# A change to a kernel

A Trainium2 kernel in raw Bass. Each change is traced through the code before it is run; then its result is given, and at the end why.

## The inputs

From the reference program:

~~~python
D_MODEL = 1024
BATCH = 1
SEQ = 1024
DEPTH = 2
MIX_WIDTH = D_MODEL
A_WIDTH = MIX_WIDTH // 2
B_WIDTH = MIX_WIDTH - A_WIDTH
A_HEADS = 8
A_HEAD_DIM = A_WIDTH // A_HEADS
B_HEADS = 8
CHUNK = 128
CONV_WIDTH = 3
IN_COLS = 2 * A_WIDTH + 3 * B_WIDTH
POOL_WINDOWS = (2, 4, 8, 16)
POOL_GROUPS = len(POOL_WINDOWS)
POOL_GROUP_DIM = D_MODEL // POOL_GROUPS
N_GROUPS = 4
EXPERTS_PER_GROUP = 8
N_EXPERTS = N_GROUPS * EXPERTS_PER_GROUP
TOP_K = 2
D_EXPERT = D_MODEL // 2
DISPATCH_BLOCK = 128
EPS = 1e-6
N_EVEN = (DEPTH + 1) // 2
N_ODD = DEPTH // 2
kernel_name = "hybrid_sgu_conv_pool_hmoe_adaln"
_drawn_inputs = setup_inputs
def setup_inputs(seed: int = 0) -> dict:
    key = jax.random.key(seed)
    ks = jax.random.split(key, 24)
    D = D_MODEL
    def nrm(k, shape, scale):
        return jax.random.normal(k, shape, jnp.float32) * scale
    gate_offset = jnp.concatenate([jnp.zeros((2 * D,), jnp.float32), jnp.ones((D,), jnp.float32),
                                   jnp.zeros((2 * D,), jnp.float32), jnp.ones((D,), jnp.float32)])
    return {
        "x": nrm(ks[0], (BATCH, SEQ, D), 1.0),
        "c": nrm(ks[1], (BATCH, D), 1.0),
        "w_ada": nrm(ks[2], (DEPTH, D, 6 * D), 0.25 * D ** -0.5),
        "b_ada": nrm(ks[3], (DEPTH, 6 * D), 0.02) + gate_offset,
        "norm_mix_g": 1.0 + nrm(ks[4], (DEPTH, D), 0.02),
        "norm_ffn_g": 1.0 + nrm(ks[5], (DEPTH, D), 0.02),
        "w_in_even": nrm(ks[6], (N_EVEN, D, IN_COLS), D ** -0.5),
        "sgu_norm_g": 1.0 + nrm(ks[7], (N_EVEN, A_WIDTH), 0.02),
        "w_spatial": nrm(ks[8], (N_EVEN, A_HEADS, CHUNK, CHUNK), CHUNK ** -0.5),
        "b_spatial": 1.0 + nrm(ks[9], (N_EVEN, A_HEADS, CHUNK), 0.02),
        "conv_w": nrm(ks[10], (N_EVEN, CONV_WIDTH, B_WIDTH), CONV_WIDTH ** -0.5),
        "w_out_even": nrm(ks[11], (N_EVEN, MIX_WIDTH, D), MIX_WIDTH ** -0.5),
        "w_pool": nrm(ks[12], (N_ODD, POOL_GROUPS, POOL_GROUP_DIM, POOL_GROUP_DIM), POOL_GROUP_DIM ** -0.5),
        "pool_scale": 1.0 + nrm(ks[13], (N_ODD, D), 0.02),
        "w_group_router": nrm(ks[14], (DEPTH, D, N_GROUPS), D ** -0.5),
        "b_group_router": nrm(ks[15], (DEPTH, N_GROUPS), 0.01),
        "w_expert_router": nrm(ks[16], (DEPTH, D, N_EXPERTS), D ** -0.5),
        "b_expert_router": nrm(ks[17], (DEPTH, N_EXPERTS), 0.01),
        "moe_w_gate": nrm(ks[18], (DEPTH, N_EXPERTS, D, D_EXPERT), D ** -0.5),
        "moe_w_up": nrm(ks[19], (DEPTH, N_EXPERTS, D, D_EXPERT), D ** -0.5),
        "moe_w_down": nrm(ks[20], (DEPTH, N_EXPERTS, D_EXPERT, D), D_EXPERT ** -0.5),
        "final_norm_g": 1.0 + nrm(ks[21], (D,), 0.02),
    }
def setup_inputs(seed=0):
    import zlib
    import numpy as np
    out = dict(_drawn_inputs(seed))
    spreads = {}
    factors = {'sgu_norm_g': 8.575,
     'pool_scale': 10.155,
     'b_group_router': 26.301,
     'b_expert_router': 11.318,
     'final_norm_g': 7.581,
     'norm_ffn_g': 3.132,
     'b_spatial': 4.304}
    for name, (base, spread) in spreads.items():
        noise = np.random.default_rng([zlib.crc32(name.encode()), seed]).standard_normal(out[name].shape)
        drawn = base * np.exp(spread * noise) if base else spread * noise
        out[name] = __import__('jax').numpy.asarray(drawn.astype(out[name].dtype))
    for name, factor in factors.items():
        out[name] = (out[name] * factor).astype(out[name].dtype)
    return out
~~~

## The kernel

This version passes the check below. Parts that the changes do not touch are left out, as marked.

~~~python
import concourse.bass as bass
from concourse import mybir
from contextlib import ExitStack
class Chain:
    def __init__(self, engine, sem):
        self.engine, self.sem, self.count, self.index = engine, sem, 0, None
    def value(self):
        return self.count if self.index is None else self.index * self.per + self.count
    def link(self, ins):
        self.count += 1
        ins.then_inc(self.sem, 1)
        self.engine.wait_ge(self.sem, self.value())
    def enter(self, index, per):
        self.index, self.per, self.start = index, per, self.count
    def leave(self, trips):
        assert self.count - self.start == self.per, (self.count - self.start, self.per)
        self.count, self.index = self.start + trips * self.per, None
def hybrid_trunk(nc, x, c, w_ada, b_ada, norm_mix_g, norm_ffn_g, w_in_even, sgu_norm_g, w_spatial,
# ... lines 19 to 23 left out
    P = 128
    S, D = x.shape[1], x.shape[2]
    NT, KD = S // P, D // P
    LAYERS = w_ada.shape[0]
    A = D // 2
    KA = A // P
    HEADS = w_spatial.shape[1]
    HD = A // HEADS
# ... lines 32 to 47 left out
    CH = 512
    HALF = D // 2
    assert NT == KD == 8 and LAYERS == 2 and P == w_spatial.shape[2] and CH == FE == A
    NMOD = 6
    SH_M, SC_M, G_M, SH_F, SC_F, G_F = range(NMOD)
# ... lines 53 to 65 left out
    mod_dram = [nc.dram_tensor(f"mod_rows{l}", [NMOD, D], F32, kind="Internal").ap() for l in range(LAYERS)]
    ctx = ExitStack()
    with ctx:
        KB = 1024
        base = (nc.sbuf_base + 31) // 32 * 32
        X0 = base
        W0 = X0 + 32 * KB
        Z0 = W0 + 96 * KB
        H0 = Z0 + 16 * KB
        G0 = H0 + 32 * KB
        T0 = G0 + 8 * KB
# ... lines 77 to 79 left out
        def at(name, shape, off, dt=F32):
            return nc.alloc_sbuf_tensor_at(name, shape, dt, offset=off)
        def small(name, shape, dt=F32):
            n = 4
            for s in shape[1:]:
                n *= s
            off = cursor[0]
            cursor[0] = (off + n + 31) // 32 * 32
            assert cursor[0] <= END, (name, cursor[0], END)
            return at(name, shape, off, dt)
        xr = at("x_rows", [P, NT, D], X0)
        SLOT = 16 * KB
        SA, SB_, SC, SD, SE, SF = [W0 + i * SLOT for i in range(6)]
# ... lines 93 to 96 left out
        gate_x = at("extra_gate_w", [P, KD, FE], SE)
        up_x = at("extra_up_w", [P, KD, FE], SF)
# ... lines 99 to 117 stand in the diff
        RING, HRING = 4, 2
        HI0 = SF + 8 * KB
        piece = [at(f"in_w{q}", [P, KD, P], SC + 4 * q * KB) for q in range(RING)]
        piece_lo = [at(f"in_w_low{q}", [P, KD, P], SC + 4 * q * KB, F32R) for q in range(RING)]
        piece_hi = [at(f"in_w_high{q}", [P, KD, P], HI0 + 4 * q * KB, F32R) for q in range(HRING)]
        PIECES = 4 * KA
# ... lines 124 to 175 left out
        grow = [at(f"gain_row{s}", [P, D], G0 + 4 * KB * s) for s in range(2)]
# ... lines 177 to 201 left out
        seen = routing("hots_up_to", [P, NE, NT], BF16)
# ... lines 203 to 219 left out
        cmp_t = at("block_compare", [1, XW, NE], T0 + 8 * KB)
        eid_f = at("extra_expert_f", [1, XB + 2], T0 + 10 * KB)
        ident = small("ident", [P, P])
        ones = small("ones", [P, P])
# ... lines 224 to 233 stand in the diff
        r_b = [small(f"router_b{l}", [P, NR]) for l in range(LAYERS)]
        a_pos = small("a_position", [P, NT, 2])
        a_exp = small("a_expert", [P, NT, 2])
        gates = small("gates", [P, NT, 2])
        nblk = at("more_blocks", [P, NE], T0 + 11 * KB + 128)
# ... lines 239 to 255 left out
        slot_gate = small("slot_gate", [P, NBLK])
        tok = small("token", [P, NBLK], U32)
        idx_g = small("extra_gather_index", [P, 1], U32)
        idx_s = small("extra_scatter_index", [P, 1], U32)
        gate_c = small("extra_gate", [P, 1])
# ... lines 261 to 283 stand in the diff
        piece_loaded = [sem(f"piece_loaded{q}") for q in range(RING)]
        v_loaded = sem("v_loaded")
# ... lines 286 to 291 stand in the diff
        unit_high, unit_low, unit_done = sem("unit_high"), sem("unit_low"), sem("unit_done")
        consts = sem("consts")
        bands_ready, pool_scaled = sem("bands_ready"), sem("pool_scaled")
        dve_chain, act_chain, pool_chain = sem("dve_chain"), sem("act_chain"), sem("pool_chain")
        vec_T, vec_ready, c_exp_ready = sem("vec_T"), sem("vec_ready"), sem("c_exp_ready")
        acc_init = sem("acc_init")
        cond0_used, cond_used = sem("cond0_used"), sem("cond_used")
        acc0_ready, acc_ready, part_summed = sem("acc0_ready"), sem("acc_ready"), sem("part_summed")
        mod_cols0, mod_ready0 = sem("mod_cols0"), sem("mod_ready0")
# ... lines 301 to 307 stand in the diff
        ws_T, ws_kept, ws_masked = sem("ws_T"), sem("ws_kept"), sem("ws_masked")
# ... lines 309 to 334 left out
        out_ready, out_stored = sem("out_ready"), sem("out_stored")
# ... lines 336 to 343 stand in the diff
            return PIECES + 3 + q
        def mix_high(t):
            return PIECES + 2 + (KD + t if t else 0)
        def mix_low(t):
            return PIECES + 2 + t
# ... lines 349 to 354 left out
        def load_piece(queue, w):
            at_col = col["cbux"[w // KA]] * A + w % KA * P
            queue.dma_start(piece[w % RING][:, :, :], inv[:, :, at_col:at_col + P])\
                 .then_inc(piece_loaded[w % RING], 16)
        @block.sync
# ... lines 360 to 366 stand in the diff
            sp.wait_ge(acc_init, 1)
            sp.dma_start(acc0[0:1, :], b_ada[0:1, 0:2 * D]).then_inc(cond0_loaded[0], 16)
            ada0 = w_ada[0].rearrange("(k p) n -> p k n", p=P)
# ... lines 370 to 373 left out
                sp.dma_start(cond0[q][:, :, :], ada0[:, 2 * q:2 * q + 2, D:2 * D]).then_inc(cond0_loaded[q], 16)
# ... lines 375 to 391 stand in the diff
                sp.dma_start(r_w[l][:, :, NG:NR],
                             w_expert_router[l].rearrange("(p k) n -> p k n", p=P)).then_inc(const_loaded, 16)
# ... lines 394 to 402 stand in the diff
                q = (h % 2) * HD
                sp.dma_start(bsp[q:q + HD, h // 2, :], b_spatial[0, h].partition_broadcast(HD))\
                  .then_inc(sgu_loaded, 16)
            sp.wait_ge(proj_done, 8 * KA)
            sp.wait_ge(conv_done, 1)
# ... lines 408 to 415 stand in the diff
                sp.dma_start(xr[:, 2 * i:2 * i + 2, :], xv[:, 2 * i:2 * i + 2, :]).then_inc(x_loaded[i], 16)
            def load_unit(i):
# ... lines 418 to 421 left out
                if kind[0] == "D":
                    src = moe_w_down[l, e].rearrange("(p h k) d -> h p (k d)", p=P, h=2)
                else:
                    src = (moe_w_gate if kind[0] == "G" else moe_w_up)[l, e].rearrange("(p h k) f -> h p (k f)", p=P, h=2)
                sp.dma_start(raw[i % SLOTS][:, :], src[h]).then_inc(unit_loaded[i % SLOTS], 16)
# ... lines 427 to 455 left out
            sp.dma_start(grow[0][:, :], mod_dram[1][G_M].partition_broadcast(P)).then_inc(rows1_loaded, 16)
# ... lines 457 to 460 left out
            for dst, src in ((a1b, SC_M), (b1b, SH_M)):
                sp.dma_start(dst[:, :], mod_dram[1][src].partition_broadcast(P)).then_inc(rows1_loaded, 16)
            for dst, src in ((a_ffn[1], SC_F), (b_ffn[1], SH_F)):
                sp.dma_start(dst[:, :], mod_dram[1][src].partition_broadcast(P)).then_inc(ffn1_loaded, 16)
# ... lines 465 to 467 left out
            for t in range(NT):
                load_y(0, t)
                if t == YB - 1:
                    sp.dma_start(grow[1][:, :], mod_dram[1][G_F].partition_broadcast(P)).then_inc(gain1_loaded, 16)
# ... lines 472 to 474 left out
            sp.dma_start(grow[0][:, :], final_norm_g.partition_broadcast(P)).then_inc(final_loaded, 16)
# ... lines 476 to 484 left out
        def _(pool):
# ... lines 486 to 488 left out
            def note(ins, chain=pool_chain):
                made[0] += 1
                ins.then_inc(chain, 1)
            def settle():
                pool.wait_ge(pool_chain, made[0])
# ... lines 494 to 505 left out
            note(g.iota(row_id[:, :], [[1, P]], base=0, channel_multiplier=0, allow_small_or_imprecise_dtypes=True))
            settle()
            note(g.affine_select(out=ident[:, :], in_=ident[:, :], compare_op=ALU.not_equal, fill=1.0,
                                 base=0, pattern=[[-1, P]], channel_multiplier=1))
            note(g.affine_select(out=lower[:, :], in_=lower[:, :], compare_op=ALU.is_ge, fill=0.0,
# ... lines 511 to 530 stand in the diff
            pool.wait_ge(ws_kept, 1)
# ... lines 532 to 537 left out
            def tile_low(t):
                pool.wait_ge(w_high, mix_high(t))
                for part in range(2):
                    half = slice(part * KA, (part + 1) * KA)
                    last = g.tensor_tensor(mix_lo(t)[:, half, :], mix_tile(part, t),
                                           mix_hi(t)[:, half, :].bitcast(F32), ALU.subtract)
                last.then_inc(w_low, 1)
# ... lines 545 to 576 left out
            def gather_rows(l, index, dst, done):
                g.sem_inc(transfers, 1)
                g.indirect_dma_start(out=dst[:, :], out_offset=None, in_=xn_dram[l],
                                     in_offset=bass.IndirectOffsetOnAxis(ap=index, axis=0),
                                     bounds_check=last_token, oob_is_err=False).then_inc(done, 16)
            def scatter_rows(l, index, src, done):
                g.sem_inc(transfers, 1)
                g.indirect_dma_start(out=y_dram[l],
                                     out_offset=bass.IndirectOffsetOnAxis(ap=index, axis=0),
                                     in_=src[:, :], in_offset=None,
                                     bounds_check=last_assignment, oob_is_err=False).then_inc(done, 16)
# ... lines 588 to 633 left out
        def _(act):
            a = nc.scalar
# ... lines 636 to 643 stand in the diff
            for t in range(NT):
                act.wait_ge(x_loaded[t // 2], 16)
                ch.link(a.activation(hT[:, t, :], xr[:, t, :], ACT.Square, accum_out=ss[:, X_IN, t:t + 1]))
            root(X_IN, 0, NT).then_inc(x_ss, 1)
            act.wait_ge(x_rstd, 1)
            for t in range(NT):
                a.activation(xr[:, t, :], xr[:, t, :], ACT.Copy, scale=rstd[:, X_IN, t:t + 1]).then_inc(x_normed, 1)
            for t in range(NT):
                act.wait_ge(x_T, t + 1)
                src = PT if t % 2 == 0 else PA[1]
                a.activation(hT[:, :, t * P:(t + 1) * P], src.rearrange("p (k q) -> p k q", q=P), ACT.Copy)\
                 .then_inc(x_T_kept, 1)
            act.wait_ge(x_T_kept, NT)
# ... lines 657 to 712 stand in the diff
                if l == 0 and t == 0:
# ... lines 714 to 729 left out
            def tile_high(t):
# ... lines 731 to 735 left out
                last.then_inc(w_high, 1)
            def weight_high(q):
                a.activation(out_hi[:, q, :], out_w[q], ACT.Copy).then_inc(w_high, 1)
            for k in range(NT):
# ... lines 740 to 745 left out
                a.activation(v_sq[:, :], BANK[k % 2], ACT.Square).then_inc(v_sq_done, 1)
# ... lines 747 to 751 left out
                a.activation(vsd[:, :], vss[:, :], ACT.Sqrt, bias=eps[:, :], scale=1.0 / HD).then_inc(v_rs_half, 1)
# ... lines 753 to 760 left out
            def part_high(n, kind):
# ... lines 762 to 766 left out
                a.activation(high[k][:, :], raw[i % SLOTS][:, :], ACT.Copy).then_inc(unit_high, 1)
# ... lines 768 to 782 left out
            def moe(l):
# ... lines 784 to 810 left out
                with act.If(count > 0):
                    with act.Fori(0, XB) as j:
                        with act.If(j < count):
# ... lines 814 to 816 left out
                            a.activation(sig[:, :], BANK[0], ACT.Silu).then_inc(m["act"], 1)
# ... lines 818 to 852 left out
        def _(dve):
# ... lines 854 to 856 left out
            ch.link(v.reciprocal(inv_count[:, :], inv_count[:, :]))
# ... lines 858 to 866 stand in the diff
                    if j == 0 and q == 1:
                        dve.wait_ge(x_ss, 1)
                        v.reciprocal(rstd[:, X_IN, :], sd[:, X_IN, :]).then_inc(x_rstd, 1)
                    dve.wait_ge(cond0_loaded[q], 16 * j + (16 if q else 32))
                    for i in range(2):
                        ch.link(v.scalar_tensor_tensor(out=part, in0=cond0[q][:, i, :],
                                                       scalar=c_act[:, 2 * q + i:2 * q + i + 1],
# ... lines 874 to 920 stand in the diff
                    ch.link(v.scalar_tensor_tensor(out=conv_t[:, back:], in0=zT[:, m, 0:S - back],
                                                   scalar=conv_col(2 - back, m), in1=conv_t[:, back:],
# ... lines 923 to 929 stand in the diff
                    dve.wait_ge(proj_done, u + 1)
                    part = zT[:, m, half * CH:(half + 1) * CH]
                    v.tensor_tensor(part, BANK[u % 4], part, ALU.mult).then_inc(z_kept, 1)
                dve.wait_ge(z_kept, 2 * m + 2)
                conv(m)
            v.sem_inc(conv_done, 1)
            def v_norm(t):
                dve.wait_ge(v_sq_done, t + 1)
                v.tensor_reduce(out=vss[:, :], in_=v_sq[:, :].rearrange("p (h d) -> p h d", d=HD),
                                axis=AX.X, op=ALU.add).then_inc(v_ms_ready, 1)
# ... lines 940 to 943 left out
                dst = v_n[t % 2][:, :].rearrange("p (h d) -> p h d", d=HD)
                ch.link(v.tensor_tensor(dst, BANK[t % 2].rearrange("p (h d) -> p h d", d=HD),
                                        bc(vrs[:, :].unsqueeze(2), [P, HEADS, HD]), ALU.mult))
                v.tensor_tensor(v_n[t % 2][:, :], v_n[t % 2][:, :], gv[:, :], ALU.mult).then_inc(v_ready, 1)
            def spatial_gate(t):
                dve.wait_ge(sgu_done, t + 1)
                ch.link(v.tensor_tensor(gated[:, :], PM, bsp[:, :, :].rearrange("p m q -> p (m q)"), ALU.add))
                u = yaT[:, :, t * P:(t + 1) * P]
                v.tensor_tensor(u, u, gated[:, :].rearrange("p (m q) -> p m q", q=P), ALU.mult).then_inc(ya_ready, 1)
# ... lines 953 to 959 stand in the diff
                ch.link(v.tensor_tensor(res_t[:, :], PA[1 - t % 2], grow[0][:, :], ALU.mult))
                v.tensor_tensor(xr[:, t, :], xr[:, t, :], res_t[:, :], ALU.add).then_inc(x_mixed, 1)
            def entry_rows(l, t):
# ... lines 963 to 969 left out
                v.tensor_tensor(xn[t % 2][:, :], tmp_row[l][:, :], b_ffn[l][:, :], ALU.add).then_inc(xn_ready, 1)
            dve.wait_ge(sgu_loaded, 16 * (1 + HEADS))
            for k in range(NT + 1):
                if k < NT:
                    v_norm(k)
                if k == NT:
                    for q in range(KD):
                        dve.wait_ge(w_high, out_high(q))
# ... lines 978 to 1136 left out
            def moe(l):
# ... lines 1138 to 1182 left out
                with dve.If(count > 0):
# ... lines 1184 to 1188 left out
                    with dve.Fori(0, XB) as j:
                        with dve.If(j < count):
# ... lines 1191 to 1199 left out
                            v.scalar_tensor_tensor(out=y_o[1][:, :], in0=PA[1], scalar=gate_c[:, :],
                                                   in1=grow[1][:, :], op0=ALU.mult, op1=ALU.mult).then_inc(m["dve"], 1)
            def combine(l, t):
                dve.wait_ge(y_in_loaded[t % YB], 16 * ((l * NT + t) // YB + 1))
                ch.link(v.tensor_tensor(xr[:, t, :], xr[:, t, :], y_in[t % YB][:, 0, :], ALU.add))
                v.tensor_tensor(xr[:, t, :], xr[:, t, :], y_in[t % YB][:, 1, :], ALU.add).then_inc(combined, 1)
            moe(0)
            dve.wait_ge(rows1_loaded, 16 * 3)
            for k in range(NT + 3):
                if k < NT:
                    combine(0, k)
                if 0 <= k - 1 < NT:
# ... lines 1212 to 1219 left out
                    v.tensor_tensor(h_r[t % 2][:, :], h_r[t % 2][:, :], b1b[:, :], ALU.add).then_inc(h_ready, 1)
                if 0 <= k - 3:
                    entry_rows(1, k - 3)
                if 0 <= k - 2 < NT:
                    t = k - 2
                    dve.wait_ge(mixed1_done, t + 1)
                    v.tensor_tensor(xr[:, t, :], xr[:, t, :], PA[1], ALU.add).then_inc(x_mixed1, 1)
            moe(1)
            dve.wait_ge(final_loaded, 16)
            for k in range(NT + 1):
                if k < NT:
                    combine(1, k)
                if k >= 1:
# ... lines 1233 to 1235 left out
                    v.scalar_tensor_tensor(out=xr[:, t, :], in0=xr[:, t, :], scalar=rstd[:, N_FINAL, t:t + 1],
                                           in1=grow[0][:, :], op0=ALU.mult, op1=ALU.mult).then_inc(out_ready, 1)
        @block.tensor
        def _(pe):
            mm = nc.tensor.matmul
            def rows_to_columns(dst, src):
                for k in range(KD):
                    last = nc.tensor.transpose(dst[:, k * P:(k + 1) * P], src[:, k * P:(k + 1) * P], ident[:, :])
                return last
            def strided_to_columns(dst, src):
                by_k = src[:, :].rearrange("p (q k) -> p k q", k=KD)
                for k in range(KD):
# ... lines 1248 to 1254 stand in the diff
                if t >= 2:
                    pe.wait_ge(x_T_kept, t - 1)
# ... lines 1257 to 1263 left out
            for m in range(2):
# ... lines 1265 to 1307 stand in the diff
            def entry_T(l, t):
# ... lines 1309 to 1330 left out
            pe.wait_ge(w_low, PIECES + 1)
            pe.wait_ge(z_kept, 2 * KA)
# ... lines 1333 to 1345 left out
            for k in range(NT + 2):
                if k < NT:
                    pe.wait_ge(w_low, mix_low(k))
                    if k >= 2:
                        pe.wait_ge(x_mixed, k - 1)
                    for i in range(2 * KD):
                        half, q = (i % 2, i // 2) if k == 0 else (i // KD, i % KD)
                        if k == 0 and half == 0:
                            pe.wait_ge(out_low, q + 1)
                        dst, cols = PA[1 - k % 2][:, half * CH:(half + 1) * CH], slice(half * CH, (half + 1) * CH)
# ... lines 1356 to 1374 left out
            def gate_unit(n, kind):
                i, k = AT[n, kind], KINDS.index(kind)
                dst, h = BANK[0 if kind[0] == "G" else 1], int(kind[1])
# ... lines 1378 to 1528 left out
~~~

## The check

Each version is built for the chip and then run in the instruction-level simulator with its race detector on. The run must end, and the outputs must be finite and agree with the reference within bounds. A version can fail by a data race, a semaphore race, a deadlock, NaN or inf, wrong values, a read of memory that it has not written, or a refusal by the build. The simulator fills memory that was never written with NaN and refuses most reads of bytes that still belong to an earlier tile.

## Change 1, to the kernel above

~~~diff
--- before.py
+++ after.py
@@ -99,19 +99,15 @@
         down_x = at("extra_down_w", [P, KF, D], Z0)
         acc0 = at("cond_acc0", [P, 2 * D], SF)
         cond0 = [at(f"cond0_w{q}", [P, 2, D], SD + q * 8 * KB) for q in range(4)]
-        acc = [at(f"cond_acc{q}", [P, D], X0 + 4 * q * KB) for q in range(2)]
-        bias = [at(f"cond_bias{q}", [P, D], X0 + (8 + 4 * q) * KB) for q in range(2)]
-        CONDS = 4
-        cond = [at(f"cond_w{q}", [P, D], X0 + (16 + 4 * q) * KB) for q in range(CONDS)]
-        gain_in = at("gain_row_in", [1, D], T0 + 8 * KB)
-        row_kept = at("mod_row", [1, D], T0 + 4 * KB)
-        PARTS = [(0, m) for m in range(2, NMOD)] + [(1, m) for m in range(NMOD)]
-        N0 = NMOD - 2
-        GAIN_OF = {(0, SC_F): (norm_ffn_g[0:1, :], 1.0), (1, SC_M): (norm_mix_g[1:2, :], 1.0),
-                   (1, G_M): (pool_scale[0:1, :], 0.0), (1, SC_F): (norm_ffn_g[1:2, :], 1.0)}
-        GAINED = [n for n, q in enumerate(PARTS) if q in GAIN_OF]
-        STORED = [n for n, q in enumerate(PARTS) if q not in ((0, G_M), (0, G_F))]
-        PART_BEHIND = {4 + 9 * n // 4: n for n in range(len(PARTS))}
+        QUADS = [(0, 2, 4), (1, 0, 4), (1, 4, 2)]
+        PLUS_ONE = (SC_F - 2, SC_M, SC_F - 4)
+        GAINS = [(0, SC_F - 2, norm_ffn_g[0:1, :]), (1, SC_M, norm_mix_g[1:2, :]), (1, G_M, pool_scale[0:1, :]),
+                 (2, SC_F - 4, norm_ffn_g[1:2, :])]
+        QUAD_BEHIND = {13: 0, 21: 1, 24: 2}
+        acc = [at(f"cond_acc{q}", [P, D], X0 + 4 * q * KB) for q in range(3)]
+        CONDS = 5
+        cond = [at(f"cond_w{q}", [P, D], X0 + (12 + 4 * q) * KB) for q in range(CONDS)]
+        mod_rows = [at(f"mod_rows_of{q}", [4, D], T0 + 4 * q * KB) for q in range(3)]
         hT = at("h_columns", [P, KD, S], H0)
         h_lo = at("h_columns_low", [P, KD, S], H0, F32R)
         h_hi = at("h_columns_high", [P, KD, S], SA, F32R)
@@ -224,10 +220,12 @@
         lower = at("strictly_before", [P, P], G0)
         notb_b = small("not_before_b", [P, P], BF16)
         ones_b = small("ones_b", [P, P], BF16)
-        vec_rows = at("vector_rows", [P, P], T0)
-        vec = small("vector_columns", [P, 64])
-        c_e = small("c_exp", [P, KD])
-        c_act = small("c_act", [P, KD])
+        vec_rows = at("vector_rows", [P, P], Z0)
+        vec = at("vector_columns", [P, 96], G0 + KB)
+        c_e = at("c_exp", [P, 64], G0 + 2 * KB)
+        c_all = at("c_act", [P, 64], G0 + 3 * KB)
+        pick4 = small("pick_quarter", [P, 4])
+        pick2 = small("pick_half", [P, 2])
         mod_c = small("mod_columns", [P, 2, KD])
         a_m = small("a_mix", [P, KD])
         r_w = [small(f"router_w{l}", [P, KD, NR]) for l in range(LAYERS)]
@@ -261,23 +259,29 @@
         extra = [small(f"extra_experts{l}", [1, XB + 2], I32) for l in range(LAYERS)]
         inv_count = small("inverse_counts", [P, REACH])
         vg_mix = vec[:, 0:KD]
-        vc = vec[:, KD:2 * KD]
-        NVEC = 2 * KD + 3 * KA
+        NC = KD + D // 32 + D // 64
+        vc = vec[:, KD:KD + NC]
+        c_act = c_all[:, 0:KD]
+        c_of = {4: c_all[:, KD:KD + D // 32], 2: c_all[:, KD + D // 32:NC]}
+        pick = {4: pick4, 2: pick2}
+        CV0 = KD + NC
+        NVEC = CV0 + 3 * KA
         def conv_col(k, m):
-            return vec[:, 2 * KD + k * KA + m:2 * KD + k * KA + m + 1]
+            return vec[:, CV0 + k * KA + m:CV0 + k * KA + m + 1]
         ps = ctx.enter_context(nc.psum_tensor("ps", [P, 8 * CH], F32))
         BANK = [ps[:, i * CH:(i + 1) * CH] for i in range(8)]
         PA = [ps[:, 0:D], ps[:, D:2 * D]]
         PT = ps[:, 4 * CH:6 * CH]
         ROWS = [PT, ps[:, 6 * CH:8 * CH]]
         PM = BANK[6]
+        ORDER = [(0, 0), (1, 0), (0, 1), (1, 1)] + [(w, half) for w in range(2, PIECES) for half in range(2)]
         PL = BANK[7]
         PG_ = BANK[3]
         def sem(name):
             return ctx.enter_context(nc.semaphore(name))
         vec_loaded, const_loaded = sem("vec_loaded"), sem("const_loaded")
         x_loaded = [sem(f"x_loaded{i}") for i in range(4)]
-        bias_loaded = [sem(f"bias_loaded{q}") for q in range(2)]
+        bias_loaded = sem("bias_loaded")
         cond0_loaded = [sem(f"cond0_loaded{q}") for q in range(4)]
         cond_loaded = [sem(f"cond_loaded{q}") for q in range(CONDS)]
         gain_loaded = sem("gain_loaded")
@@ -286,6 +290,7 @@
         ws_loaded = sem("ws_loaded")
         sgu_loaded, out_w_loaded = sem("sgu_loaded"), sem("out_w_loaded")
         pool_loaded, rows1_loaded = sem("pool_loaded"), sem("rows1_loaded")
+        gain0_loaded = sem("gain0_loaded")
         rows0_loaded, ffn1_loaded = sem("rows0_loaded"), sem("ffn1_loaded")
         final_loaded, gain1_loaded = sem("final_loaded"), sem("gain1_loaded")
         unit_loaded = [sem(f"unit_loaded{s}") for s in range(SLOTS)]
@@ -301,7 +306,7 @@
         row_out, row_stored = sem("row_out"), sem("row_stored")
         x_ss, x_rstd, x_normed = sem("x_ss"), sem("x_rstd"), sem("x_normed")
         x_T, x_T_kept = sem("x_T"), sem("x_T_kept")
-        h_act, h_dve, h_pool = sem("h_act"), sem("h_dve"), sem("h_pool")
+        h_act, h_dve, h_low = sem("h_act"), sem("h_dve"), sem("h_low")
         w_high, w_low, out_low = sem("w_high"), sem("w_low"), sem("out_low")
         proj_done, proj_kept, z_kept = sem("proj_done"), sem("proj_kept"), sem("z_kept")
         conv_done = sem("conv_done")
@@ -336,8 +341,6 @@
         block = ctx.enter_context(nc.Block())
         def bc(ap, shape):
             return ap.to_broadcast(shape)
-        def h_made(k):
-            return k + (k + 1) // 2 + 1
         inv = w_in_even[0].rearrange("(k p) n -> p k n", p=P)
         col = {"u": 0, "v": 1, "b": 2, "c": 3, "x": 4}
         def out_high(q):
@@ -360,7 +363,7 @@
         def _(sp):
             sp.dma_start(vec_rows[0:KD, :], norm_mix_g[0].rearrange("(m p) -> m p", p=P)).then_inc(vec_loaded, 16)
             sp.dma_start(vec_rows[KD:2 * KD, :], c[0].rearrange("(m p) -> m p", p=P)).then_inc(vec_loaded, 16)
-            sp.dma_start(vec_rows[2 * KD:NVEC, :],
+            sp.dma_start(vec_rows[CV0:NVEC, :],
                          conv_w[0].rearrange("k (m p) -> (k m) p", p=P)).then_inc(vec_loaded, 16)
             for i in range(4):
                 sp.dma_start(xr[:, 2 * i:2 * i + 2, :], xv[:, 2 * i:2 * i + 2, :]).then_inc(x_loaded[i], 16)
@@ -375,17 +378,20 @@
             for w in range(RING):
                 load_piece(sp, w)
             sp.dma_start(ws_raw[:, :, :], w_spatial[0].rearrange("h t s -> t h s")).then_inc(ws_loaded, 16)
-            def part_loads(n):
-                l, m = PARTS[n]
-                if n >= 2:
-                    sp.wait_ge(cond_used, KD * (n - 1))
-                sp.dma_start(bias[n % 2][0:1, :], b_ada[l:l + 1, m * D:(m + 1) * D]).then_inc(bias_loaded[n % 2], 16)
-                for k in range(KD):
-                    if KD * n + k >= CONDS:
-                        sp.wait_ge(cond_used, KD * n + k - CONDS + 1)
-                    sp.dma_start(cond[k % CONDS][:, :],
-                                 w_ada[l].rearrange("(k p) n -> k p n", p=P)[k, :, m * D:(m + 1) * D])\
-                      .then_inc(cond_loaded[k % CONDS], 16)
+            def quad_loads(n, i):
+                l, m0, parts = QUADS[n]
+                rows = P // parts
+                for j in range(parts):
+                    sp.dma_start(acc[n][j * rows:j * rows + 1, :], b_ada[l:l + 1, (m0 + j) * D:(m0 + j + 1) * D])\
+                      .then_inc(bias_loaded, 16)
+                for g in range(D // rows):
+                    if i >= CONDS:
+                        sp.wait_ge(cond_used, i - CONDS + 1)
+                    sp.dma_start(cond[i % CONDS][:, :],
+                                 w_ada[l, g * rows:(g + 1) * rows, m0 * D:(m0 + parts) * D]
+                                 .rearrange("r (j d) -> j r d", d=D)).then_inc(cond_loaded[i % CONDS], 16)
+                    i += 1
+                return i
             for l in range(LAYERS):
                 sp.dma_start(r_w[l][:, :, 0:NG],
                              w_group_router[l].rearrange("(p k) n -> p k n", p=P)).then_inc(const_loaded, 16)
@@ -394,9 +400,15 @@
                 sp.dma_start(r_b[l][:, 0:NG], b_group_router[l].partition_broadcast(P)).then_inc(const_loaded, 16)
                 sp.dma_start(r_b[l][:, NG:NR], b_expert_router[l].partition_broadcast(P)).then_inc(const_loaded, 16)
             sp.wait_ge(acc_init, 2)
-            for n in range(len(PARTS)):
-                part_loads(n)
-            sp.wait_ge(part_summed, len(PARTS))
+            for n, j, src in GAINS:
+                sp.dma_start(mod_rows[n][j:j + 1, :], src).then_inc(gain_loaded, 16)
+            i = 0
+            for n in range(len(QUADS)):
+                i = quad_loads(n, i)
+            for n, (l, m0, parts) in enumerate(QUADS):
+                sp.wait_ge(row_out, n + 1)
+                sp.dma_start(mod_dram[l][m0:m0 + parts, :], mod_rows[n][0:parts, :]).then_inc(row_stored, 16)
+            sp.wait_ge(part_summed, len(QUADS))
             sp.dma_start(v_w[:, :, :], inv[:, :, col["v"] * A:(col["v"] + 1) * A]).then_inc(v_loaded, 16)
             sp.dma_start(gv[:, :], sgu_norm_g[0].partition_broadcast(P)).then_inc(sgu_loaded, 16)
             for h in range(HEADS):
@@ -408,8 +420,10 @@
             ow = w_out_even[0].rearrange("(k p) n -> p k n", p=P)
             for part, q0, n in zip(out_parts, (0, 4, 6, 7), (4, 2, 1, 1)):
                 sp.dma_start(part[:, :, :], ow[:, q0:q0 + n, :]).then_inc(out_w_loaded, 16)
+            sp.wait_ge(row_stored, 16 * len(QUADS))
+            for i, m in enumerate((G_M, G_F)):
+                sp.dma_start(grow[i][:, :], mod_dram[0][m].partition_broadcast(P)).then_inc(gain0_loaded, 16)
             sp.wait_ge(v_done, NT)
-            sp.wait_ge(row_stored, 16 * len(STORED))
             sp.dma_start(a_ffn[0][:, :], mod_dram[0][SC_F].partition_broadcast(P)).then_inc(rows0_loaded, 16)
             sp.dma_start(b_ffn[0][:, :], mod_dram[0][SH_F].partition_broadcast(P)).then_inc(rows0_loaded, 16)
             for i in range(4):
@@ -511,20 +525,26 @@
                                  base=-1, pattern=[[1, P]], channel_multiplier=-1))
             settle()
             g.sem_inc(consts, 1)
+            for i, tile in enumerate((pick4, pick2)):
+                note(g.memset(tile[:, :], 0.0))
+            for tile in mod_rows:
+                note(g.memset(tile[:, :], 1.0))
+            settle()
+            for parts in (4, 2):
+                for j in range(parts):
+                    rows = P // parts
+                    note(g.memset(pick[parts][j * rows:(j + 1) * rows, j:j + 1], 1.0))
+                settle()
             pool.wait_ge(x_T, NT)
-            for q in range(2):
-                note(g.memset(bias[q][:, :], 0.0))
+            for tile in acc:
+                note(g.memset(tile[:, :], 0.0))
             settle()
             g.sem_inc(acc_init, 1)
             def piece_low(w):
                 pool.wait_ge(w_high, w + 1)
                 g.tensor_tensor(piece_lo[w % RING][:, :, :], piece[w % RING][:, :, :],
                                 piece_hi[w % HRING][:, :, :].bitcast(F32), ALU.subtract).then_inc(w_low, 1)
-            piece_low(0)
-            for k in range(1, KD, 2):
-                pool.wait_ge(h_dve, h_made(k))
-                g.tensor_tensor(h_lo[:, k, :], hT[:, k, :], h_hi[:, k, :].bitcast(F32), ALU.subtract).then_inc(h_pool, 1)
-            for w in range(1, PIECES):
+            for w in range(2, PIECES):
                 piece_low(w)
             pool.wait_ge(w_high, PIECES + 1)
             g.tensor_tensor(v_lo[:, :, :], v_w[:, :, :], v_hi[:, :, :].bitcast(F32), ALU.subtract).then_inc(w_low, 1)
@@ -636,8 +656,12 @@
             ch = Chain(act, act_chain)
             def root(which, t0, t1):
                 return a.activation(sd[:, which, t0:t1], ss[:, which, t0:t1], ACT.Sqrt, bias=eps[:, :], scale=1.0 / D)
+            for rows, at_row in ((32, 2 * KD), (64, 2 * KD + D // 32)):
+                for j in range(P // rows):
+                    act.dma_start(vec_rows[at_row:at_row + D // rows, j * rows:(j + 1) * rows],
+                                  c[0].rearrange("(g r) -> g r", r=rows)).then_inc(vec_loaded, 16)
             act.wait_ge(vec_ready, 1)
-            a.activation(c_e[:, :], vc, ACT.Exp, scale=-1.0).then_inc(c_exp_ready, 1)
+            a.activation(c_e[:, 0:NC], vc, ACT.Exp, scale=-1.0).then_inc(c_exp_ready, 1)
             act.wait_ge(consts, 1)
             a.activation(notb_b[:, :], lower[:, :], ACT.Copy, bias=-1.0)
             a.activation(ones_b[:, :], ones[:, :], ACT.Copy)
@@ -657,56 +681,39 @@
             def piece_high(w):
                 act.wait_ge(piece_loaded[w % RING], 16 * (w // RING + 1))
                 a.activation(piece_hi[w % HRING][:, :, :], piece[w % RING][:, :, :], ACT.Copy).then_inc(w_high, 1)
+            piece_high(0)
             act.wait_ge(mod_ready0, 1)
-            piece_high(0)
-            for k in range(KD):
-                a.activation(h_hi[:, k, :], hT[:, k, :], ACT.Identity, scale=a_m[:, k:k + 1],
-                             bias=mod_c[:, SH_M, k:k + 1]).then_inc(h_act, 1)
-            piece_high(1)
-            def load_gain(i):
-                src = GAIN_OF[PARTS[GAINED[i]]][0]
-                act.dma_start(gain_in[0:1, :], src).then_inc(gain_loaded, 16)
-            def part_row(n):
-                l, m = PARTS[n]
-                if n in GAINED:
-                    act.wait_ge(row_out, n + 1)
-                    i = GAINED.index(n)
-                    if i + 1 < len(GAINED):
-                        load_gain(i + 1)
-                else:
-                    act.wait_ge(part_summed, n + 1)
-                    if l == 0 and m in (G_M, G_F):
-                        a.activation(grow[0 if m == G_M else 1][:, :], ROWS[n % 2], ACT.Copy).then_inc(row_out, 1)
-                        return
-                    act.wait_ge(row_stored, 16 * STORED.index(n)) if STORED.index(n) else None
-                    a.activation(row_kept[0:1, :], ROWS[n % 2][0:1, :], ACT.Copy).then_inc(row_out, 1)
-                    act.wait_ge(row_out, n + 1)
-                act.dma_start(mod_dram[l][m:m + 1, :], row_kept[0:1, :]).then_inc(row_stored, 16)
-            load_gain(0)
+            for half in range(2):
+                tokens = slice(half * CH, (half + 1) * CH)
+                for b in range(KD // 2):
+                    for k in (2 * b, 2 * b + 1):
+                        a.activation(h_hi[:, k, tokens], hT[:, k, tokens], ACT.Identity, scale=a_m[:, k:k + 1],
+                                     bias=mod_c[:, SH_M, k:k + 1]).then_inc(h_act, 1)
+                    if half == 0 and b == 0:
+                        piece_high(1)
+                    act.wait_ge(h_act, 12 * half + 3 * b + 2)
+                    a.activation(hT[:, k, tokens], hT[:, k, tokens], ACT.Identity, scale=a_m[:, k:k + 1],
+                                 bias=mod_c[:, SH_M, k:k + 1]).then_inc(h_act, 1)
             dst = (zT, ybT, yaT)
-            for u in range(8 * KA):
-                m, half = u % (2 * KA) // 2, u % 2
+            for u, (w, half) in enumerate(ORDER):
                 if u < 6 * KA:
                     act.wait_ge(proj_done, u + 1)
-                    a.activation(dst[u // (2 * KA)][:, m, half * CH:(half + 1) * CH], BANK[u % 4], ACT.Copy)\
+                    a.activation(dst[w // KA][:, w % KA, half * CH:(half + 1) * CH], BANK[u % 4], ACT.Copy)\
                      .then_inc(proj_kept, 1)
                 if half:
                     act.wait_ge(proj_done, u + 1)
-                    if u // 2 + RING < PIECES:
-                        act.wait_ge(w_low, u // 2 + 1)
-                        load_piece(act, u // 2 + RING)
-                    if u // 2 + HRING < PIECES:
-                        piece_high(u // 2 + HRING)
-                n = PART_BEHIND.get(u)
-                if n is not None:
-                    part_row(n)
+                    if w + RING < PIECES:
+                        act.wait_ge(w_low, w + 1)
+                        load_piece(act, w + RING)
+                    if w + HRING < PIECES:
+                        piece_high(w + HRING)
                 if u == 8 * KA - 4:
                     act.wait_ge(v_loaded, 16)
                     a.activation(v_hi[:, :, :], v_w[:, :, :], ACT.Copy).then_inc(w_high, 1)
             act.wait_ge(ws_T, 1)
             act.wait_ge(conv_done, 1)
             a.activation(wsT[:, :, :], PT.rearrange("p (k q) -> p k q", q=P), ACT.Copy).then_inc(ws_kept, 1)
-            act.wait_ge(row_stored, 16 * len(STORED))
+            act.wait_ge(row_stored, 16 * len(QUADS))
             def entry_squares(l, t):
                 which = N_FFN0 if l == 0 else N_FFN1
                 act.wait_ge(x_mixed if l == 0 else x_mixed1, t + 1)
@@ -858,9 +865,9 @@
             dve.wait_ge(vec_T, 1)
             v.tensor_copy(vec[:, 0:NVEC], PM[:, 0:NVEC]).then_inc(vec_ready, 1)
             dve.wait_ge(c_exp_ready, 1)
-            ch.link(v.tensor_scalar(c_e[:, :], c_e[:, :], 1.0, None, ALU.add))
-            ch.link(v.reciprocal(c_e[:, :], c_e[:, :]))
-            ch.link(v.tensor_tensor(c_act[:, :], c_e[:, :], vc, ALU.mult))
+            ch.link(v.tensor_scalar(c_e[:, 0:NC], c_e[:, 0:NC], 1.0, None, ALU.add))
+            ch.link(v.reciprocal(c_e[:, 0:NC], c_e[:, 0:NC]))
+            ch.link(v.tensor_tensor(c_all[:, 0:NC], c_e[:, 0:NC], vc, ALU.mult))
             for j in range(2):
                 part = acc0[:, j * D:(j + 1) * D]
                 for q in range(4):
@@ -874,47 +881,62 @@
                                                        in1=part, op0=ALU.mult, op1=ALU.add))
                     v.sem_inc(cond0_used, 1)
                 v.sem_inc(acc0_ready, 1)
+            def piece_low(w):
+                dve.wait_ge(w_high, w + 1)
+                v.tensor_tensor(piece_lo[w][:, :, :], piece[w][:, :, :], piece_hi[w][:, :, :].bitcast(F32), ALU.subtract)\
+                 .then_inc(w_low, 1)
+            piece_low(0)
             dve.wait_ge(mod_cols0, 1)
             ch.link(v.tensor_copy(mod_c[:, :, :], PM[:, 0:2 * KD].rearrange("p (m k) -> p m k", k=KD)))
             ch.link(v.scalar_tensor_tensor(out=a_m[:, :], in0=mod_c[:, SC_M, :], scalar=1.0, in1=vg_mix,
                                            op0=ALU.add, op1=ALU.mult))
             v.sem_inc(mod_ready0, 1)
             dve.wait_ge(x_T_kept, NT)
-            for k in range(KD):
-                dve.wait_ge(h_act, k + 1)
-                v.tensor_scalar(hT[:, k, :], hT[:, k, :], a_m[:, k:k + 1], mod_c[:, SH_M, k:k + 1],
-                                ALU.mult, ALU.add).then_inc(h_dve, 1)
-                if k % 2 == 0:
-                    dve.wait_ge(h_dve, h_made(k))
-                    v.tensor_tensor(h_lo[:, k, :], hT[:, k, :], h_hi[:, k, :].bitcast(F32), ALU.subtract)\
-                     .then_inc(h_dve, 1)
-            def gained_row(n):
-                i = GAINED.index(n)
-                dve.wait_ge(gain_loaded, 16 * (i + 1))
-                if STORED.index(n):
-                    dve.wait_ge(row_stored, 16 * STORED.index(n))
-                v.scalar_tensor_tensor(out=row_kept[0:1, :], in0=ROWS[n % 2][0:1, :], scalar=GAIN_OF[PARTS[n]][1],
-                                       in1=gain_in[0:1, :], op0=ALU.add, op1=ALU.mult).then_inc(row_out, 1)
-            def part_sum(n):
-                if n >= 2:
-                    dve.wait_ge(part_summed, n - 1)
-                    if n - 2 in GAINED:
-                        gained_row(n - 2)
-                dve.wait_ge(bias_loaded[n % 2], 16 * (n // 2 + 1))
-                for k in range(KD):
-                    dve.wait_ge(cond_loaded[k % CONDS], n * 32 + 16 * (k // CONDS + 1))
-                    ch.link(v.scalar_tensor_tensor(out=acc[n % 2][:, :], in0=cond[k % CONDS][:, :],
-                                                   scalar=c_act[:, k:k + 1],
-                                                   in1=acc[n % 2][:, :] if k else bias[n % 2][:, :],
+            def h_rest(k, half):
+                tokens = slice(half * CH, (half + 1) * CH)
+                v.tensor_tensor(h_lo[:, k, tokens], hT[:, k, tokens], h_hi[:, k, tokens].bitcast(F32), ALU.subtract)\
+                 .then_inc(h_low, 1)
+            for half in range(2):
+                tokens = slice(half * CH, (half + 1) * CH)
+                for b in range(KD // 2):
+                    k = 2 * b
+                    dve.wait_ge(h_act, 12 * half + 3 * b + 1)
+                    v.tensor_scalar(hT[:, k, tokens], hT[:, k, tokens], a_m[:, k:k + 1], mod_c[:, SH_M, k:k + 1],
+                                    ALU.mult, ALU.add).then_inc(h_dve, 1)
+                    if b:
+                        dve.wait_ge(h_act, 12 * half + 3 * b)
+                        h_rest(k - 1, half)
+                    dve.wait_ge(h_dve, 4 * half + b + 1)
+                    h_rest(k, half)
+                    if half == 0 and b == 1:
+                        piece_low(1)
+                dve.wait_ge(h_act, 12 * half + 12)
+                h_rest(KD - 1, half)
+            def quad_sum(n, i):
+                l, m0, parts = QUADS[n]
+                dve.wait_ge(bias_loaded, 16 * sum(q[2] for q in QUADS[:n + 1]))
+                for g in range(D * parts // P):
+                    dve.wait_ge(cond_loaded[i % CONDS], 16 * (i // CONDS + 1))
+                    ch.link(v.scalar_tensor_tensor(out=acc[n][:, :], in0=cond[i % CONDS][:, :],
+                                                   scalar=c_of[parts][:, g:g + 1], in1=acc[n][:, :],
                                                    op0=ALU.mult, op1=ALU.add))
                     v.sem_inc(cond_used, 1)
+                    i += 1
                 v.sem_inc(acc_ready, 1)
-            for n in range(len(PARTS)):
-                part_sum(n)
-            for n in range(len(PARTS) - 2, len(PARTS)):
-                if n in GAINED:
-                    dve.wait_ge(part_summed, n + 1)
-                    gained_row(n)
+                return i
+            def quad_rows(n):
+                parts, one = QUADS[n][2], PLUS_ONE[n]
+                dve.wait_ge(part_summed, n + 1)
+                dve.wait_ge(gain_loaded, 16 * len(GAINS))
+                v.scalar_tensor_tensor(out=mod_rows[n][0:parts, :], in0=ROWS[n % 2][0:parts, :],
+                                       scalar=ident[0:parts, one:one + 1], in1=mod_rows[n][0:parts, :],
+                                       op0=ALU.add, op1=ALU.mult).then_inc(row_out, 1)
+            i = 0
+            for n in range(len(QUADS)):
+                i = quad_sum(n, i)
+                if n:
+                    quad_rows(n - 1)
+            quad_rows(len(QUADS) - 1)
             def conv(m):
                 ch.link(v.tensor_scalar(conv_t[:, :], zT[:, m, :], conv_col(2, m), None, ALU.mult))
                 for back in (1, 2):
@@ -923,7 +945,7 @@
                                                    op0=ALU.mult, op1=ALU.add))
                 ch.link(v.tensor_tensor(ybT[:, m, :], ybT[:, m, :], conv_t[:, :], ALU.mult))
             dve.wait_ge(proj_kept, 6 * KA)
-            dve.wait_ge(row_stored, 16 * len(STORED))
+            dve.wait_ge(row_stored, 16 * len(QUADS))
             for m in range(KA):
                 for half in range(2):
                     u = 6 * KA + 2 * m + half
@@ -953,7 +975,7 @@
             def residual(t):
                 dve.wait_ge(mixed_done, t + 1)
                 if t == 0:
-                    dve.wait_ge(row_out, 1)
+                    dve.wait_ge(gain0_loaded, 32)
                 else:
                     dve.wait_ge(x_mixed, t)
                 dve.wait_ge(x_loaded[t // 2], 32)
@@ -1248,7 +1270,7 @@
                     last = nc.tensor.transpose(dst[:, k * P:(k + 1) * P], by_k[:, k, :], ident[:, :])
                 return last
             pe.wait_ge(consts, 1)
-            pe.wait_ge(vec_loaded, 16 * 3)
+            pe.wait_ge(vec_loaded, 16 * 9)
             nc.tensor.transpose(PM[:, 0:NVEC], vec_rows[0:NVEC, :], ident[0:NVEC, 0:NVEC]).then_inc(vec_T, 1)
             for t in range(NT):
                 pe.wait_ge(x_normed, t + 1)
@@ -1265,43 +1287,38 @@
                 pe.wait_ge(acc0_ready, m + 1)
                 last = to_columns(m, acc0[:, m * D:(m + 1) * D])
             last.then_inc(mod_cols0, 1)
-            def sum_part(n):
+            def sum_quad(n):
+                parts = QUADS[n][2]
                 pe.wait_ge(acc_ready, n + 1)
                 if n >= 2:
                     pe.wait_ge(row_out, n - 1)
-                if n < 2:
-                    pe.wait_ge(mod_ready0, 1)
                 for half in range(2):
-                    last = mm(ROWS[n % 2][:, half * CH:(half + 1) * CH], ones[:, :],
-                              acc[n % 2][:, half * CH:(half + 1) * CH], start=True, stop=True)
+                    last = mm(ROWS[n % 2][0:parts, half * CH:(half + 1) * CH], pick[parts][:, :],
+                              acc[n][:, half * CH:(half + 1) * CH], start=True, stop=True)
                 last.then_inc(part_summed, 1)
-            def project(w):
+            def project(u):
+                w, half = ORDER[u]
                 pe.wait_ge(w_low, w + 1)
-                for half in range(2):
-                    u = 2 * w + half
-                    if u >= 4:
-                        done = u - 3
-                        pe.wait_ge(*((proj_kept, done) if done <= 6 * KA else (z_kept, done - 6 * KA)))
-                    tokens = slice(half * CH, (half + 1) * CH)
-                    for k in range(KD):
-                        if u == 0:
-                            if k % 2:
-                                pe.wait_ge(h_pool, k // 2 + 1)
-                            else:
-                                pe.wait_ge(h_dve, h_made(k) + 1)
-                        w_hi, w_lo = piece_hi[w % HRING][:, k, :], piece_lo[w % RING][:, k, :]
-                        mm(BANK[u % 4], w_hi, h_hi[:, k, tokens], start=k == 0, stop=False)
-                        mm(BANK[u % 4], w_hi, h_lo[:, k, tokens], start=False, stop=False)
-                        last = mm(BANK[u % 4], w_lo, h_hi[:, k, tokens], start=False, stop=k == KD - 1)
-                    last.then_inc(proj_done, 1)
-                    if u in PART_BEHIND:
-                        sum_part(PART_BEHIND[u])
+                if u >= 4:
+                    done = u - 3
+                    pe.wait_ge(*((proj_kept, done) if done <= 6 * KA else (z_kept, done - 6 * KA)))
+                tokens = slice(half * CH, (half + 1) * CH)
+                for k in range(KD):
+                    if u in (0, 2):
+                        pe.wait_ge(h_low, half * KD + k + 1)
+                    w_hi, w_lo = piece_hi[w % HRING][:, k, :], piece_lo[w % RING][:, k, :]
+                    mm(BANK[u % 4], w_hi, h_hi[:, k, tokens], start=k == 0, stop=False)
+                    mm(BANK[u % 4], w_hi, h_lo[:, k, tokens], start=False, stop=False)
+                    last = mm(BANK[u % 4], w_lo, h_hi[:, k, tokens], start=False, stop=k == KD - 1)
+                last.then_inc(proj_done, 1)
+                if u in QUAD_BEHIND:
+                    sum_quad(QUAD_BEHIND[u])
             pe.wait_ge(x_T_kept, NT)
             pe.wait_ge(mod_ready0, 1)
-            for w in range(PIECES):
-                project(w)
+            for u in range(2 * PIECES):
+                project(u)
             pe.wait_ge(ws_loaded, 16)
-            pe.wait_ge(row_out, len(PARTS))
+            pe.wait_ge(row_out, len(QUADS))
             for h in range(HEADS):
                 last = nc.tensor.transpose(PT[:, h * P:(h + 1) * P], ws_raw[:, h, :], ident[:, :])
             last.then_inc(ws_T, 1)
~~~

### Trace

1. Hunks in order.
 - Allocation: `PARTS` becomes `QUADS`; three `acc` at X0, five `cond` at X0+12 KiB, `mod_rows` at T0.
 - `vec_rows` moves to Z0; `vec`, `c_e`, `c_all` move into G0; `pick4`, `pick2` are new.
 - `NC`, `CV0`, `c_of`, `ORDER`; one `bias_loaded`; `gain0_loaded`; `h_pool` becomes `h_low`.
 - SP: quad loads, gains, stores, gain rows.
 - Pool: memsets; `piece_low` from 2.
 - ACT: six small loads, halves of `h_hi`, half of `hT`, projection order.
 - DVE: `piece_low(0)`, `piece_low(1)`, `h_rest`, `quad_sum`, `quad_rows`, new waits.
 - PE: `vec_loaded` 144, `sum_quad`, `project(u)`.

2. Does the vector table line up? KD=8, NC=8+32+16=56, CV0=64, NVEC=76, under 96. SP fills rows 0-7, 8-15 and 64-75. ACT fills rows 16-47 with rows=32 and 48-63 with rows=64. Partition j*32+r of column 16+g then holds c[32g+r]. `c_all` column 8+g comes from `vec` column 16+g, which is `c_of[4][:, g]`; `c_of[2]` is columns 40-55. DMAs: 3+4+2=9, so 144 is exact.

3. Do the X0 tiles fit? `acc` takes 12 KiB and five `cond` take 20 KiB: 32 KiB exactly. Pool waits `x_T, NT` before clearing `acc`, then raises `acc_init` to 2, on which SP waits. The old contents of `xr` have been transposed by then.

4. Is each weight multiplied by the right c? Quad 0: rows=32, 32 groups; partition j*32+r receives w_ada[0, 32g+r, (2+j)*D+d]. DVE runs 1024*4/128=32 trips. Quad 2: rows=64, 16 groups, DVE 1024*2/128=16 trips. Biases land on partitions 0,32,64,96 or 0,64, once per part. The source is 3-D against a 2-D tile with equal element totals and the same walk; the partition step is on the tile's dim 0. Whether the builder insists on equal ranks is not visible.

5. Can ring waits be met early? Trip i=0 waits cond_loaded[0] 16; i=5 waits 32 on slot 0, and its load waits cond_used 1. Last i=79: slot 4, 16*16=256, its load after cond_used 75. The Trainium skill's DMA page warns about two DMAs in flight on one semaphore; here the earlier slot use was consumed first. `bias_loaded`: quad 0 waits 64. Quad 1's biases are issued after the load of i=31 waited cond_used 27, by when DVE had passed 64. Quad 2's follow cond_used 59, after the wait for 128. Closed.

6. Are `mod_rows` right? Pool sets them to 1.0, settles, and only then gives `acc_init` 2; gains follow, all four waited as 64. `one` is 2, 1, 0 for the quads, and the ident column is one only on that partition. Quad 0 row 2 becomes (scale+1)*g. Quad 1 row 1 likewise, row 2 is G_M*pool_scale, others times 1. Quad 2 row 0 is SC_F. All partitions start at 0. The PSUM operand is the single in0, legal on DVE. The end T0+12 KiB equals the old `gain_in` end. Hidden T0 tenants during the prologue cannot be checked; `conv` still waits on `row_stored`.

7. Picks: zero memset, settle, then ones at partitions starting 0/32/64/96. PE reaches them through acc_init, SP, DMA, DVE, `acc_ready`. M=4 or 2 with N=512 is one bank per matmul.

8. The h stage. ACT gives three increments per b, 12 per half. DVE b=0 half 0: waits 1, when `h_hi` of k=0 is done, rewrites `hT` k=0, waits h_dve 1, makes low 0. ACT waits 2 before rewriting k=1 in place. b=1: DVE waits 4 for k=2, then 3 for `h_rest(1)`, already met; h_dve 2; `h_rest(2)`. End of half 0 waits 12 for k=7. Half 1, b=3: 22, then 21, h_dve 8, finally 24. `h_low` rises in k order 0..7, then 8..15. Does PE match? u=0 waits k+1; u=2, (0,1), waits 9+k; u=1 and u=3 use completed halves.

9. Pieces. ACT makes `piece_high(0)` at SF+8 KiB, beyond `acc0`'s 8 KiB. DVE `piece_low(0)` waits w_high 1, `piece_low(1)` waits 2, given by ACT after b=0 without needing DVE. `w_low` has two writers: can Pool's piece 2 meet the wait for 2? Pool needs w_high 3, which ACT issues after proj_done 3; PE had then passed u=1 and its wait w_low 2. Ordered.

10. Reuse under `ORDER`: u=2 completes piece 0, and ACT then loads piece 4 and makes high 2 in slot 0. u=3 does the same for piece 1. From u=4 on, u=2w+half as before, so z units 24..31 keep their indices. Banks u%4 with proj_kept u-3 hold; a middle trip, u=13, waits 10.

11. PSUM and deadlock. `sum_quad(0)` at u=13 writes banks 4-5, after `x_T_kept` and `mod_ready0`. `sum_quad(1)` uses banks 6-7, whose PM read ended before `mod_ready0`. `sum_quad(2)` at u=24 waits row_out 1; DVE gives it after quad_sum(1), needing part_summed 1 from u=13. quad_rows(1) needs u=21, quad_rows(2) needs u=24. PE first waits on z_kept at u=28, after all of these. ACT waits on no quad semaphore directly inside the loop; its `v_loaded` wait at u=28, behind `part_summed` 3, comes after the last quad sum at u=24. The `ws` transposes wait row_out 3. No cycle.

12. Lost waits: `grow` was filled by ACT, now by DMA over `vec`, `c_e` and `c_all`. SP waits proj_done 32, conv_done 1 and row_stored 48 first, so `conv_col` reads and `c_act` reads have ended, and the DRAM rows landed. `residual(0)` waits gain0_loaded 32 for both rows. `vec_rows` at Z0 is transposed before ACT writes `zT`. The v_w load waits part_summed 3.

13. The riskiest new access is the gain row DMA over the live vector columns in G0; `sp.wait_ge(conv_done, 1)` closes it. Next is shared `w_low`, closed by w_high 3 behind proj_done 3. No printed fault remains; hidden placements in T0 and G0 and the 3-D DMA source leave some doubt. Forecast: the version passes.

Verdict before the run: it passes the check (chance of passing: 80 in 100).

### Result

The version passed the check. It also gave the right result on a Trainium2 chip.

## Why change 1 passed

A near version failed with a data race:

~~~text
RaceCondition: Serialization hazard (Pool instruction with Q7 core 0 writing SBUF partitions 32-47 then Pool instruction with Q7 core 2 writing SBUF partitions 32-47): the earlier instruction is Pool instruction #26 and engine Pool is only synchronized with Pool instructions through #24 when the current instruction issues; two Q7 cores both reading, or both writing, the same 16 SBUF partitions at the same time can corrupt data and hang the Pool engine (seen on trn2 hardware). Make the Pool engine wait for the earlier instruction's completion before it issues the current one.
Earlier instruction:
[cut]
~~~

From that version to this one:

~~~diff
--- before.py
+++ after.py
@@ -535,4 +535,5 @@
                     rows = P // parts
                     note(g.memset(pick[parts][j * rows:(j + 1) * rows, j:j + 1], 1.0))
+                settle()
             pool.wait_ge(x_T, NT)
             for tile in acc:
~~~

The new Pool memsets are the easiest place to break. With `parts` 4, `pick[parts][j * rows:(j + 1) * rows, j:j + 1]` starts at partitions 0, 32, 64, 96. Q7 cores count from the operand's start, so core 0 writes 32-47 for j=1. With `parts` 2 the first memset covers 0-63, and core 2 writes 32-47. The tiles `pick4` and `pick2` differ, but the partitions are the same. The GPSIMD page of the Trainium skill says consecutive Pool instructions are no barrier between cores; counting from the start partition, and the rule for two writing cores, come from the message.

The near version has no `settle()` in `for parts in (4, 2):`. Its message names core 0, then core 2, both writing 32-47, with Pool synchronized only through #24 while the earlier is #26. The likely pair is the j=1 quarter and the j=0 half. The added `settle()` waits on `pool_chain` for all memsets made. After the second trip it also separates the half starting at 64 (core 0 on 64-79) from the full-height `acc` memset (core 4 there). Inside one trip the ranges are disjoint, and the earlier `settle()` covers the zero fills.

The trace in hindsight. The forecast was right, but no step closed the real risk. Step 7 came nearest: "zero memset, settle, then ones at partitions starting 0/32/64/96" checks the order to PE and never maps Q7 cores or cites the per-trip `settle()`. Step 13 ranks the gain row DMA riskiest instead.

False, in step 9: w_high 2 "given by ACT after b=0". `piece_high(1)` is issued inside b=0, before the rewrite of `hT` for k=1; the conclusion stands. The other counts recompute, among them 27, 59, 75, 256, 22, 24 and 48.

The pass settles step 4's doubt about operand ranks. Steps 6 and 13 left T0 and G0 tenants to left-out lines; simulator and chip gave no failure there.

To carry over. When Pool memsets with different start partitions or heights are added, map each Q7 core from each operand's start and require a wait or an explicit drain wherever two cores meet on the same 16 partitions, even in different tiles.
